# A change to a kernel

A Trainium2 kernel in Tile. Each change is traced through the code before it is run; then its result is given, and at the end why.

## The inputs

From the reference program:

~~~python
D_MODEL = 1024
BATCH = 1
SEQ = 1024
DEPTH = 2
GRID_W = 64
CTX_LEN = 256
HEAD_DIM = 64
GLA_HEADS = 4
NA_HEADS = 6
SWA_HEADS = 6
SWA_KV_HEADS = 2
GLA_W = GLA_HEADS * HEAD_DIM
NA_W = NA_HEADS * HEAD_DIM
SWA_W = SWA_HEADS * HEAD_DIM
SWA_KV_W = SWA_KV_HEADS * HEAD_DIM
MIX_WIDTH = GLA_W + NA_W + SWA_W
GLA_RANK = 16
GLA_TAU = 16.0
GLA_CHUNK = 64
NA_KH = 8
NA_KW = 16
NA_QW = 16
NA_CB = NA_KW + NA_QW
SWA_WINDOW = 128
SWA_BLOCK = 128
ROPE_THETA = 10000.0
NORM_EPS = 1e-6
D_FF = -(-8 * D_MODEL // (3 * 256)) * 256
IN_SPLITS = (GLA_W, GLA_W, GLA_W, GLA_W, GLA_RANK, GLA_RANK, NA_W, NA_W, NA_W, SWA_W, SWA_KV_W, SWA_KV_W)
IN_WIDTH = sum(IN_SPLITS)
kernel_name = 'hybrid_parallel_head_groups_dit'
_drawn_inputs = setup_inputs
def setup_inputs(seed: int = 0) -> dict:
    key = jax.random.key(seed)
    ks = jax.random.split(key, 24)
    f32 = jnp.float32
    D = D_MODEL
    def nrm(k, shape, s):
        return jax.random.normal(k, shape, f32) * s
    return {
        'x': nrm(ks[0], (BATCH, SEQ, D), 1.0),
        'c': nrm(ks[1], (BATCH, D), 1.0),
        'ctx': nrm(ks[2], (BATCH, CTX_LEN, D), 1.0),
        'c_ctx': nrm(ks[3], (D,), 1.0),
        'w_mod': nrm(ks[4], (DEPTH, D, 6 * D), 0.5 * D ** -0.5),
        'b_mod': nrm(ks[5], (DEPTH, 6 * D), 0.02),
        'norm_mix': 1.0 + nrm(ks[6], (DEPTH, D), 0.05),
        'norm_ffn': 1.0 + nrm(ks[7], (DEPTH, D), 0.05),
        'w_in': nrm(ks[8], (DEPTH, D, IN_WIDTH), D ** -0.5),
        'gla_wa2_f': nrm(ks[9], (DEPTH, GLA_RANK, GLA_W), GLA_RANK ** -0.5),
        'gla_ba_f': nrm(ks[10], (DEPTH, GLA_W), 0.5),
        'gla_wa2_b': nrm(ks[11], (DEPTH, GLA_RANK, GLA_W), GLA_RANK ** -0.5),
        'gla_ba_b': nrm(ks[12], (DEPTH, GLA_W), 0.5),
        'gla_norm': 1.0 + nrm(ks[13], (DEPTH, GLA_W), 0.05),
        'na_rpb': nrm(ks[14], (DEPTH, NA_HEADS, 2 * NA_KH - 1, 2 * NA_KW - 1), 0.1),
        'swa_sink': nrm(ks[15], (DEPTH, SWA_HEADS), 0.5),
        'w_out': nrm(ks[16], (DEPTH, MIX_WIDTH, D), MIX_WIDTH ** -0.5),
        'w_gate': nrm(ks[17], (DEPTH, D, D_FF), D ** -0.5),
        'w_up': nrm(ks[18], (DEPTH, D, D_FF), D ** -0.5),
        'w_down': nrm(ks[19], (DEPTH, D_FF, D), D_FF ** -0.5),
        'final_norm': 1.0 + nrm(ks[20], (D,), 0.05),
    }
def setup_inputs(seed=0):
    import zlib
    import numpy as np
    out = dict(_drawn_inputs(seed))
    spreads = {}
    factors = {'norm_mix': 3.772,
     'gla_wa2_f': 3.36,
     'gla_wa2_b': 3.295,
     'gla_norm': 7.884,
     'na_rpb': 8.0,
     'swa_sink': 8.0,
     'norm_ffn': 6.167}
    for name, (base, spread) in spreads.items():
        noise = np.random.default_rng([zlib.crc32(name.encode()), seed]).standard_normal(out[name].shape)
        drawn = base * np.exp(spread * noise) if base else spread * noise
        out[name] = jnp.asarray(drawn.astype(out[name].dtype))
    for name, factor in factors.items():
        out[name] = (out[name] * factor).astype(out[name].dtype)
    return out
~~~

## The kernel

This version passes the check below. Parts that the changes do not touch are left out, as marked.

~~~python
import math
from contextlib import ExitStack
import numpy as np
import concourse.bass as bass
import concourse.tile as tile
from concourse import mybir
from concourse.masks import make_identity
from concourse._compat import with_exitstack
F32 = mybir.dt.float32
F32R = mybir.dt.float32r
I32 = mybir.dt.int32
AF = mybir.ActivationFunctionType
ALU = mybir.AluOpType
AX = mybir.AxisListType
# ... lines 15 to 17 left out
KD = 8
T = 1024
C = 256
N = T + C
DEPTH = 2
# ... lines 23 to 26 left out
B0, B1, BC = (0, 512), (512, 512), (1024, 256)
KR = (4, 16)
RP_H, RP_W = 23, 63
def host_constants():
    f = np.float32
    t = np.arange(T)
    row = (t // 64).astype(f)
# ... lines 34 to 76 left out
def hybrid_layers(ctx: ExitStack, tc: tile.TileContext, A, K, out):
    nc = tc.nc
    V, S, G, PE, SY = nc.vector, nc.scalar, nc.gpsimd, nc.tensor, nc.sync
    cst = ctx.enter_context(tc.tile_pool(name="cst", bufs=1))
    big = ctx.enter_context(tc.tile_pool(name="big", bufs=1))
    wp = ctx.enter_context(tc.tile_pool(name="wp", bufs=1))
    wk = ctx.enter_context(tc.tile_pool(name="wk", bufs=1))
    sm = ctx.enter_context(tc.tile_pool(name="sm", bufs=8))
    ps = ctx.enter_context(tc.tile_pool(name="ps", bufs=1, space=PSUM))
    dr = ctx.enter_context(tc.tile_pool(name="dr", bufs=1, space=DRAM))
    uid = [0]
    def nm(s):
        uid[0] += 1
        return f"{s}_{uid[0]}"
# ... lines 91 to 94 left out
    def t_w2(s, shape=(128, 512), dt=F32):
        return wk.tile(list(shape), dt, tag="w2", name=nm(s), bufs=6)
    def t_ev(s):
        return wk.tile([128, 512], F32, tag="ev", name=nm(s), bufs=3)
    def t_rt(s):
        return wk.tile([128, 112], F32, tag="rt", name=nm(s), bufs=2)
    def t_p(s):
        return wk.tile([128, 640], F32, tag="p5", name=nm(s), bufs=4)
    def p_a(s):
        return ps.tile([128, 512], F32, tag="pa", name=nm(s), bufs=2)
    def p_b(s):
        return ps.tile([128, 512], F32, tag="pb", name=nm(s), bufs=3)
    def p_c(s):
        return ps.tile([128, 512], F32, tag="pc", name=nm(s), bufs=3)
# ... lines 109 to 120 left out
    rows = t_w2("rows", (128, 128))
# ... lines 122 to 132 left out
    pv = cst.tile([128, 64], F32, name="pv")
    bmT = cst.tile([128, 96], F32, name="bmT")
# ... lines 135 to 137 left out
    sT = cst.tile([128, KD, 32], F32, name="sT")
# ... lines 139 to 151 left out
    modT = [cst.tile([128, 2, 48], F32, name=f"modT{l}") for l in range(DEPTH)]
    av = [cst.tile([128, 2, 2, 8], F32, name=f"av{l}") for l in range(DEPTH)]
# ... lines 154 to 159 left out
    xD = [dr.tile([128, KD, N], F32, name=f"xD{l}") for l in range(DEPTH)]
# ... lines 161 to 171 left out
    def t_raw(name, shape, dt=F32):
        return wp.tile(shape, dt, tag="wr", name=nm(name), bufs=2)
    def run(gen):
        for _ in gen:
            pass
    def merge(a, b, na, nb, drain=True):
        live = [True, True]
        while live[0] or (drain and live[1]):
# ... lines 180 to 192 left out
        h = wp.tile(shape, F32R, tag="wx", name=nm(name + "h"), bufs=8)
        S.activation(h, raw, AF.Copy)
        l = wp.tile(shape, F32R, tag="wx", name=nm(name + "l"), bufs=8)
# ... lines 196 to 218 left out
    def mod_vectors(l, w):
        for v in range(2):
            V.scalar_tensor_tensor(av[l][:, w, v], modT[l][:, v, 24 * w + 8:24 * w + 16], 1.0,
                                   pv[:, 16 + 16 * w + 8 * l:24 + 16 * w + 8 * l], ALU.add, ALU.mult)
    def modulation_first(l):
        acc = p_a("mod")
# ... lines 225 to 236 left out
        tp = p_a("modt")
# ... lines 238 to 246 left out
    def modulation(l, u0, u1, alloc, bank):
        def fetch(i):
            u, q = u0 + i // 4, i % 4
            if u == u1:
                return None
            rv = alloc().rearrange("p (k f) -> p k f", k=2)
            G.dma_start(rv, A["w_mod"][l, 256 * q:256 * q + 256, 512 * u:512 * u + 512]
                        .rearrange("(k p) f -> p k f", p=128))
            return rv
        ahead = fetch(0)
        yield
        for u in range(u0, u1):
            mac = wk.tile([128, 128], F32, tag="mac", name=nm("mac"), bufs=1)
            for q in range(4):
                rv, ahead = ahead, fetch(4 * (u - u0) + q + 1)
                acc = bank("mod")
                for k in range(2):
                    for j in range(4):
                        PE.matmul(acc[32 * j:32 * j + 32, 0:128], sT[:, 2 * q + k, :], rv[:, k, 128 * j:128 * j + 128],
                                  start=(k == 0), stop=(k == 1), tile_position=(0, 32 * j))
                if q == 0:
                    V.tensor_copy(mac, acc[:, 0:128])
                else:
                    V.tensor_tensor(mac, mac, acc[:, 0:128], ALU.add)
                yield
            tp = bank("modt")
            PE.transpose(tp[:, 0:128], mac, ident)
            for v in range(2):
                V.tensor_tensor(modT[l][:, v, 4 * u:4 * u + 4],
                                tp[:, 0:128].rearrange("p (j r) -> p j r", r=32)[:, :, v],
                                bmT[:, 48 * l + 4 * u:48 * l + 4 * u + 4], ALU.add)
            if u == 3 or u == 9:
                mod_vectors(l, u // 6)
            yield
    def square_sums(x, blks):
        ss = {}
        def add(k, blk):
# ... lines 284 to 295 left out
    def token_rstd(ss, n):
# ... lines 297 to 299 left out
        rq = small("rq", 8)
# ... lines 301 to 328 left out
    def block_rstd(ss, blk):
        rq = token_rstd(ss[blk[0]], blk[1])
# ... lines 331 to 382 left out
    def gla(l, hh, hl, ctx_out, before, given):
# ... lines 384 to 417 left out
        for o, n in blks:
            tp = p_b("zt")
# ... lines 420 to 454 left out
        def chain():
            state = [[None, None], [None, None]]
            for d, blk, visit in ((0, BC, 0), (1, BC, 1), (0, B0, 0), (1, B1, 0), (0, B1, 1), (1, B0, 1)):
                for p in range(2):
                    state[p][d] = yield from gla_block(l, p, d, blk, visit, qT[p], kT[p], oT[p], vtile,
                                                       state[p][d], ctx_out or blk is not BC)
        def finish():
            fb = blks if ctx_out else blks[1:]
            pb = p_b("gms")
            for p in range(2):
                for o, n in fb:
                    sq = t_w2("osq")
                    S.activation(sq[:, :n], oT[p][:, o:o + n], AF.Square)
                    for j in range(n // 128):
                        c = 2 * (10 * p + o // 128 + j)
                        PE.matmul(pb[:, c:c + 2], sq[:, 128 * j:128 * j + 128], bones, start=True, stop=True)
# ... lines 471 to 473 left out
            for p in range(2):
                gn = pv[:, 56 + 2 * l + p:57 + 2 * l + p]
                for o, n in fb:
                    nt, c = n // 128, 2 * (10 * p + o // 128)
                    sg = t_w2("sg")
                    SY.dma_start(sg[:, :n], sgD[l][p][:, o:o + n])
                    bc = t_w2("bc")
                    V.tensor_copy(bc[:, :n].rearrange("p (j c) -> p j c", c=64),
                                  fq[:, c:c + 2 * nt].unsqueeze(2).to_broadcast([128, 2 * nt, 64]))
                    tp = p_c("fqt")
                    for j in range(nt):
                        PE.transpose(tp[:, 128 * j:128 * j + 128], bc[:, 128 * j:128 * j + 128], ident)
                    ov = oT[p][:, o:o + n]
                    V.scalar_tensor_tensor(ov, ov, gn, tp[:, :n], ALU.mult, ALU.mult)
                    G.tensor_tensor(ov, ov, sg[:, :n], ALU.mult)
# ... lines 489 to 491 left out
    def gla_block(l, p, d, blk, visit, qT, kT, oT, vtile, st_in, full):
        o, n = blk
        nt, nch = n // 128, n // 64
        la = t_w2("lac")
        SY.dma_start(la[:, :n], laD[l][2 * p + d][:, o:o + n])
        bp = p_b("bp")
        for j in range(nt):
            PE.matmul(bp[:, j * 128:(j + 1) * 128], la[:, j * 128:(j + 1) * 128], tri[:, d, :], start=True, stop=True)
# ... lines 500 to 503 left out
        if full:
            qi, ki = t_w2("qi"), t_w2("ki")
            S.activation(qi[:, :n], bp[:, :n], AF.Exp, scale=1.0 / 16)
            V.tensor_tensor(qi[:, :n], qi[:, :n], qT[:, o:o + n], ALU.mult)
            S.activation(ki[:, :n], bp[:, :n], AF.Exp, scale=-1.0 / 16)
            V.tensor_tensor(ki[:, :n], ki[:, :n], kT[:, o:o + n], ALU.mult)
        bl = small("bl", 8)
        V.tensor_copy(bl[:, :nch], bv[:, :, last])
        ke = t_w2("ke")
        V.tensor_tensor(ke[:, :n].rearrange("p (a b) -> p a b", b=64),
                        bl[:, :nch].unsqueeze(2).to_broadcast([128, nch, 64]), bv, ALU.subtract)
        S.activation(ke[:, :n], ke[:, :n], AF.Exp, scale=1.0 / 16)
        V.tensor_tensor(ke[:, :n], ke[:, :n], kT[:, o:o + n], ALU.mult)
        yield
        tp = p_b("ket")
        for j in range(nt):
            PE.transpose(tp[:, j * 128:(j + 1) * 128], ke[:, j * 128:(j + 1) * 128], ident)
        kx = t_w2("kx")
        V.tensor_copy(kx[:, :n], tp[:, :n])
# ... lines 523 to 525 left out
        for c in range(nch):
            r = 64 * (c % 2)
            t = o // 128 + c // 2
            for h in range(2):
                PE.matmul(csv(c)[64 * h:64 * h + 64],
# ... lines 531 to 534 left out
        sx = wk.tile([128, 7, 64], F32, tag="sx", name=nm("sx"), bufs=2)
        st_out = wk.tile([128, 64], F32, tag="gst", name=nm("gst"), bufs=6)
        enter, cur = {}, st_in
        for i, c in enumerate(order):
            nxt = st_out if i == nch - 1 else sx[:, i, :]
            enter[c] = cur
            if cur is None:
                V.tensor_copy(nxt, csv(c))
            else:
                V.scalar_tensor_tensor(nxt, cur, dec[:, c:c + 1], csv(c), ALU.mult, ALU.add)
# ... lines 545 to 548 left out
        at = [p_c("at"), p_c("at")]
        for c in range(nch):
            for h in range(2):
                cv = slice(c * 64, (c + 1) * 64)
                PE.matmul(at[h][64 * (c % 2):64 * (c % 2) + 64, (c // 2) * 64:(c // 2) * 64 + 64],
# ... lines 554 to 557 left out
        def onto(h, c0, n, lhsT, rhs, row):
            PE.matmul(op[64 * h:64 * h + 64, c0:c0 + n], lhsT, rhs, start=first[h], stop=True,
                      tile_position=(row, 64 * h), skip_group_check=True)
            first[h] = False
        for c in range(nch):
            if enter[c] is not None:
# ... lines 564 to 567 left out
        for t0 in range(0, nt, 2):
            am = t_w2("am")
            G.memset(am, 0.0)
            for h in range(2):
                for r in range(2):
                    V.copy_predicated(
                        am[64 * r:64 * r + 64].rearrange("p (j h b) -> p h j b", h=2, b=128)[:, h, :, 64 * r:64 * r + 64],
                        tri[64 * r:64 * r + 64, d, 64 * r:64 * r + 64].bitcast(I32).unsqueeze(1).to_broadcast([64, 2, 64]),
# ... lines 576 to 585 left out
        V.tensor_tensor(oT[:, o:o + n], op[:, :n], oT[:, o:o + n], ALU.add)
        return st_out
    def store_parts(dst, src, o, n, scale, grid=False):
        hi, lo = t_ev("hi"), t_ev("lo")
        hr, lr = hi.bitcast(F32R), lo.bitcast(F32R)
        if grid:
            S.activation(hr.rearrange("p (n r c) -> p r n c", r=8, c=16),
                         src.rearrange("p (r n c) -> p r n c", n=4, c=16), AF.Copy, scale=scale)
            for i in range(4):
                lv, hv = [t[:, 128 * i:128 * i + 128].rearrange("p (r c) -> p r c", c=16) for t in (lr, hi)]
                V.scalar_tensor_tensor(lv, src.rearrange("p (r c) -> p r c", c=64)[:, :, 16 * i:16 * i + 16], scale, hv,
                                       ALU.mult, ALU.subtract)
        else:
            S.activation(hr[:, :n], src[:, :n], AF.Copy, scale=scale)
            V.scalar_tensor_tensor(lr[:, :n], src[:, :n], scale, hi[:, :n], ALU.mult, ALU.subtract)
        SY.dma_start(dst[0][:, o:o + n], hi[:, :n])
        SY.dma_start(dst[1][:, o:o + n], lo[:, :n])
    def swa_proj(l, hh, hl, ctx_out):
        w_in = A["w_in"][l]
        for g in range(2):
            ws = wtok(w_in, ((2208 + 192 * g, 192), (2592 + 64 * g, 64), (2720 + 64 * g, 64)), (2, 3) if g == 0 else ())
            for o, n in (BC, B0, B1):
                sts = []
                for j in range(n // 128):
                    t = o // 128 + j
                    pt = p_a("swp")
# ... lines 612 to 615 left out
                    st = t_p("swst")
                    with tc.high_priority(600):
                        tm = t_ev("swtm")
                        S.activation(tm[:, 256:320], pt[:, 256:320], AF.Copy)
                        SY.dma_start(vswD[l][t * 128:(t + 1) * 128, 64 * g:64 * g + 64], tm[:, 256:320])
                        if o < 1024:
# ... lines 622 to 624 left out
                            V.tensor_tensor(st[:, 0:256].rearrange("p (h c) -> p h c", c=32),
                                            pt[:, 0:256].rearrange("p (h c) -> p h c", c=32),
                                            rt[:, 0:32].unsqueeze(1).to_broadcast([128, 8, 32]), ALU.mult)
                            V.tensor_tensor(m4, rev(pt, 32, [[64, 4], [-32, 2], [1, 32]]),
                                            rt[:, 32:96].rearrange("p (a c) -> p a c", a=2).unsqueeze(1)
                                            .to_broadcast([128, 4, 2, 32]), ALU.mult)
                            G.tensor_tensor(st[:, 0:256], st[:, 0:256], tm[:, 0:256], ALU.add)
# ... lines 632 to 635 left out
                    sts.append(st)
                    yield
                for i in range(1 if o == 1024 and not ctx_out else 0, 2):
                    tt = p_a("tab")
                    for j, st in enumerate(sts):
                        PE.transpose(tt[:, j * 128:(j + 1) * 128], st[:, 128 * i:128 * i + 128], ident)
                    with tc.high_priority(600):
                        store_parts(swD[l][2 * g + i], tt, o, n, qsc if i else -0.125)
    def nv_proj(l, hh, hl):
        w_in = A["w_in"][l]
        ws = wtok(w_in, ((1824, 384),), (3,))
        for t in range(10):
            pt = p_a("nvp")
            proj_tok(ws, hh, hl, t, pt, 0, 384)
            ev = t_ev("nvev")
# ... lines 651 to 654 left out
    def nqk_proj(l, hh, hl, ctx_out):
        w_in = A["w_in"][l]
        for p in range(3):
            for qk in range(2):
                w = wcols(w_in, 1056 + 384 * qk + 128 * p)
                for blk in (BC, B0, B1):
                    o, n = blk
                    if blk is BC and qk == 0 and not ctx_out:
                        continue
                    pt = p_a("nqk")
                    proj_T(w, hh, hl, blk, pt)
                    store_parts(naD[l][2 * p + qk], pt, o, n, 1.0 if qk else -0.125, qk == 0 and blk is not BC)
# ... lines 667 to 678 left out
    def qk(dst, q, k, qs, ks):
        PE.matmul(dst, qs(q), ks(k[0]), start=True, stop=False)
        line[:] = [PE.matmul(dst, qs(q), ks(k[1]), start=False, stop=True)]
    def softmax_pair(nl, emit_loc, emit_ctx, bias, nsk, m, sums):
        sc = p_c("sc")
        pr = [t_p("P") if nsk is not None else wp.tile([128, 640], F32, tag="wx", name=nm("P"), bufs=8)
              for _ in range(2)]
# ... lines 686 to 688 left out
        for i in range(2 if nl else 0):
            sl.append(p_c("sl"))
            emit_loc(i, sl[i][:, 0:nl])
        for i in range(2):
            V.tensor_scalar(pr[i][:, nl:nl + 256], sc[:, i * 256:(i + 1) * 256], 1.0,
                            BIG if nsk is None else nsk[:, i:i + 1], ALU.mult, ALU.min, accum_out=m[:, i:i + 1])
            if nl:
                V.tensor_tensor_reduce(out=pr[i][:, 0:nl], in0=sl[i][:, 0:nl], in1=bias(i), scale=1.0,
                                       scalar=m[:, i:i + 1], op0=ALU.add, op1=ALU.min, accum_out=m[:, i:i + 1])
        for i in range(2):
            P = pr[i][:, 0:nl + 256]
            exps[:] = [S.activation(P, P, AF.Exp, bias=m[:, i:i + 1], scale=-1.0, accum_out=sums[:, i:i + 1])]
        return pr
    exps, line = [], []
# ... lines 703 to 707 left out
    def turn_pair(pr, nck, banks):
        res = []
        for g, c in enumerate(range(0, nck, 2)):
            w = min(2, nck - c)
            tp = banks[g]("ptp")
            for cc in range(w):
                for i in range(2):
                    line[:] = [PE.transpose(tp[:, (cc * 2 + i) * 128:(cc * 2 + i + 1) * 128],
                                            pr[i][:, (c + cc) * 128:(c + cc + 1) * 128], ident)]
            pT = t_w2("pT")
            if c >= 2:
                S.activation(pT[:, :w * 256], tp[:, :w * 256], AF.Copy)
            else:
                V.tensor_copy(pT[:, :w * 256], tp[:, :w * 256])
            res.append(pT)
        return res
    def pv_pair(pT, nck, vfun, op):
        for c in range(nck):
            for i in range(2):
                o = ((c % 2) * 2 + i) * 128
                line[:] = [PE.matmul(op[64 * i:64 * i + 64], vfun(i, c), pT[c // 2][:, o:o + 128],
                                     start=(c == 0), stop=(c == nck - 1), tile_position=(0, 64 * i))]
    def denominators(mins, sums, nt, nsk=None, grid=False):
        bc = t_w2("bc")
        n = 128 * nt
        rr = small("rr", 8)
        if nsk is not None:
            e = small("e", 8)
            V.tensor_tensor(e[:, :2 * nt].rearrange("p (j h) -> p j h", h=2),
                            mins[:, :2 * nt].rearrange("p (j h) -> p j h", h=2),
                            nsk.unsqueeze(1).to_broadcast([128, nt, 2]), ALU.subtract)
            S.activation(e[:, :2 * nt], e[:, :2 * nt], AF.Exp)
            V.tensor_tensor(sums[:, :2 * nt], sums[:, :2 * nt], e[:, :2 * nt], ALU.add)
        V.reciprocal(rr[:, :2 * nt], sums[:, :2 * nt])
        V.tensor_copy(bc[:, :n].rearrange("p (j c) -> p j c", c=64),
                      rr[:, :2 * nt].unsqueeze(2).to_broadcast([128, 2 * nt, 64]))
        rt = p_b("rrt")
        for j in range(nt):
            PE.transpose(rt[:, 128 * j:128 * j + 128], bc[:, 128 * j:128 * j + 128], ident)
        ys = t_w2("ys")
# ... lines 748 to 753 left out
    def normalised(ys, op, nt, grid=False):
# ... lines 755 to 759 left out
        V.tensor_tensor(dst, dst, num, ALU.mult)
    def pipeline(tiles):
        late = []
        def step(scores=None):
            if scores is None or len(late) == 2:
                turns, values = late.pop(0)
# ... lines 766 to 771 left out
        for scores, turns, values in tiles:
            step(scores)
            late.append((turns, values))
            yield
        while late:
            step()
    def swa_mix(l, ctx_out):
# ... lines 779 to 782 left out
        def tile(pair, qs, nsk, b, i, jt, nt, box):
            lo, hi = (max(i - 1, 0), min(i + 2, 8)) if i < 8 else (0, 0)
            m0 = 128 * (lo - i + 1) if i < 8 else 0
            cks = list(range(lo, hi)) + [8, 9]
            nl = 128 * (hi - lo)
            def qsl(x):
                return x[:, i * 128:(i + 1) * 128]
            def scores():
                if jt == 0:
                    box["m"], box["sums"] = small("m", 8), small("sums", 8)
                box[jt] = softmax_pair(
                    nl,
                    lambda a, dst: qk(dst, qs[a], ks[pair[a][0]], qsl, lambda x: x[:, lo * 128:hi * 128]),
                    lambda a, dst: qk(dst, qs[a], ks[pair[a][0]], qsl, lambda x: x[:, T:N]),
                    lambda a: swam[:, m0:m0 + nl], nsk,
                    box["m"][:, 2 * jt:2 * jt + 2], box["sums"][:, 2 * jt:2 * jt + 2])
            def vf(a, c):
                o = cks[c] * 128 + 64 * pair[a][0]
                return vsw[:, o:o + 64]
            def turns():
                box[jt] = turn_pair(box[jt], len(cks), (p_b, p_b, p_b))
                if jt == nt - 1:
                    box["ys"] = denominators(box["m"], box["sums"], nt, nsk)
            def values():
                if jt == 0:
                    box["op"] = p_b("swo")
                op = box["op"]
                pv_pair(box[jt], len(cks), vf, op[:, 128 * jt:128 * jt + 128])
                if jt == nt - 1:
                    ys = box["ys"]
                    normalised(ys, op, nt)
                    for a in range(2):
                        r0 = 640 + 64 * (3 * pair[a][0] + pair[a][1])
                        G.dma_start(yD[l][b][r0:r0 + 64, :], ys[64 * a:64 * a + 64, :128 * nt])
            return scores, turns, values
        def tiles():
            for pair in (((0, 0), (0, 1)), ((1, 0), (1, 1)), ((0, 2), (1, 2))):
# ... lines 820 to 822 left out
                for b, grp in enumerate(((0, 1, 2, 3), (4, 5, 6, 7), (8, 9))[:3 if ctx_out else 2]):
                    box = {}
                    for jt, i in enumerate(grp):
# ... lines 826 to 830 left out
    def na_mix(l, ctx_out):
# ... lines 832 to 834 left out
        def tile(p, qs, ks, half, n, nt, gms, vw, box):
            ctx_tile = half == 2
            def qsl(x):
                o = T + 128 * n if ctx_tile else (4 * half + n) * 128
                return x[:, o:o + 128]
            def ksl(x):
                return x[:, 0:T].rearrange("p (r c) -> p r c", c=64)[:, 4 * half:4 * half + 12, CS[n]:CS[n] + 32]
            def scores():
                if n == 0:
                    box["m"], box["sums"] = small("m", 8), small("sums", 8)
                box[n] = softmax_pair(
                    0 if ctx_tile else 384,
                    lambda j, dst: qk(dst, qs[j], ks[j], qsl, ksl),
                    lambda j, dst: qk(dst, qs[j], ks[j], qsl, lambda x: x[:, T:N]),
                    lambda j: gms[j][:, PAT[n] * 384:(PAT[n] + 1) * 384],
                    None, box["m"][:, 2 * n:2 * n + 2], box["sums"][:, 2 * n:2 * n + 2])
            def vf(a, c):
                if c < 3 and not ctx_tile:
                    o = ((n % 2) * 4 + half + c) * 128 + 64 * a
                    return vw[n // 2][:, o:o + 64]
                o = (c if ctx_tile else c - 3) * 384 + 128 * p + 64 * a
                return vctx[:, o:o + 64]
            def turns():
                box[n] = turn_pair(box[n], 2 if ctx_tile else 5, (p_a, p_a, p_b))
                if n == nt - 1:
                    box["ys"] = denominators(box["m"], box["sums"], nt, grid=not ctx_tile)
            def values():
                if n == 0:
                    box["op"] = p_b("nao")
                op = box["op"]
                pv_pair(box[n], 2 if ctx_tile else 5, vf, op[:, n * 128:(n + 1) * 128])
                if n == nt - 1:
                    normalised(box["ys"], op, nt, grid=not ctx_tile)
                    G.dma_start(yD[l][half][256 + 128 * p:384 + 128 * p, :], box["ys"][:, :128 * nt])
            return scores, turns, values
        def tiles():
            for p in range(3):
# ... lines 872 to 884 left out
                for i in range(2):
                    gt = t_raw("gt", [128, 16, 48])
# ... lines 887 to 892 left out
                    gts.append(gt)
                for half in range(2):
                    gms = []
                    for i in range(2):
# ... lines 897 to 899 left out
                        for pi in range(3):
                            v = gm[:, pi * 384:(pi + 1) * 384].rearrange("p (a b) -> p a b", b=32)
                            G.tensor_tensor(v, v, rev(gts[i], (15 - a0) * 48 + 47 - PCOL[pi], [[-48, 12], [-1, 32]]),
                                            ALU.add)
                        gms.append(gm)
# ... lines 905 to 908 left out
    def out_proj(l, blks):
        yh, yl = [t_h("yh") for _ in range(KD)], [t_h("yl") for _ in range(KD)]
        x = [t_s("x") for _ in range(KD)]
        nn = N if len(blks) == 3 else T
        for k in range(KD):
            SY.dma_start(x[k][:, :nn], xD[l][:, k, :nn])
        ss, add = square_sums(x, blks)
        with tc.issue_after(exps[0].ins):
            S.preload_act_table(AF.Silu)
        def part(grp):
            for o, n in grp:
                for k in range(KD):
                    r = t_w2("yr")
# ... lines 922 to 924 left out
            for m in range(KD):
                w = wcols(A["w_out"][l], 128 * m)
                for o, n in grp:
                    pt = either(p_a, p_c, "op")
                    proj_T(w, yh, yl, (o, n), pt)
                    v = 1 if o == 1024 else 0
                    V.scalar_tensor_tensor(x[m][:, o:o + n], pt[:, :n], modT[l][:, v, 16 + m:17 + m],
                                           x[m][:, o:o + n], ALU.mult, ALU.add)
                    add(m, (o, n))
                    G.dma_start(xmD[m][:, o:o + n], x[m][:, o:o + n])
                yield
        run(part(blks[:-1]))
        def norms():
            for blk in blks[:-1]:
                rs = block_rstd(ss, blk)
                yield
                r = rs()
                for k in range(KD):
                    xv = x[k][:, blk[0]:blk[0] + blk[1]]
                    if blk == BC:
                        modulate(l, 1, xv, r[:, :C], k, yh, yl, blk, False)
                    else:
                        scaled(l, xv, r, k, yh, yl, blk)
                    yield
        run(merge(part(blks[-1:]), norms(), 1, 2))
        return x, yh, yl, block_rstd(ss, blks[-1])
    def scaled(l, xv, rs, k, hh, hl, blk):
        o, n = blk
        b = modT[l][:, 0, 24 + k:25 + k]
        V.scalar_tensor_tensor(xv, xv, av[l][:, 1, 0, k:k + 1], rs[:, :n], ALU.mult, ALU.mult)
        parts(xv, b, (hh[k][:, o:o + n], hl[k][:, o:o + n]))
    def parts(v, b, dst):
        S.activation(dst[0], v, AF.Identity, bias=b)
        V.scalar_tensor_tensor(dst[1], v, b, dst[0].bitcast(F32), ALU.add, ALU.subtract)
    def t_x(s, dt=F32R):
        return wp.tile([128, 2, 512], dt, tag="wx", name=nm(s), bufs=8)
# ... lines 961 to 963 left out
    def token_sums(l, x, yh, yl, rs, ops, ctx_too):
# ... lines 965 to 969 left out
        db = sm.tile([128, 4], F32, tag="db", name=nm("db"), bufs=1)
        V.tensor_tensor(db, modT[l][:, 0, 28:32], modT[l][:, 0, 24:28], ALU.subtract)
        r = rs()
        a = av[l][:, 1, 0]
        def scale(kk):
            xv = half(x[kk], 1)
            V.scalar_tensor_tensor(xv, xv, a[:, kk:kk + 1], r, ALU.mult, ALU.mult)
        def low(v, b, dst):
            V.scalar_tensor_tensor(dst[1], v, b, dst[0].bitcast(F32), ALU.add, ALU.subtract)
# ... lines 979 to 988 left out
        b2 = [modT[l][:, 0, 28 + k:29 + k] for k in range(4)]
        for k in range(4):
# ... lines 991 to 994 left out
            ops["t3"][k] = whole(t_s("t3", F32R) if k == 0 else t_x("t3"))
            parts(v12, db[:, k:k + 1], ops["t3"][k])
        yield
        for k in range(4):
            t1, v22, v21 = half(x[k], 0), half(x[k + 4], 1), half(x[k + 4], 0)
            V.tensor_tensor(t1, v22, t1, ALU.subtract)
            if ctx_too:
                V.tensor_tensor(v21, v21, t1, ALU.subtract)
                ops["t2"][k] = whole(t_s("t2", F32R) if k else t_x("t2"))
# ... lines 1004 to 1021 left out
    def gates_seven(l, x, yh, yl, rs, ctx_too):
# ... lines 1023 to 1029 left out
        def load(f, name, i):
            t = t_raw("wr", [128, KD, 128])
# ... lines 1032 to 1035 left out
        def made(v):
            t = t_x("ws")
# ... lines 1038 to 1040 left out
        def weights():
# ... lines 1042 to 1045 left out
            for j, (f, name) in enumerate(jobs):
# ... lines 1047 to 1051 left out
                s1, s2, s3 = t_w2("s1"), t_w2("s2"), t_w2("s3")
                G.tensor_tensor(s1, a21, a22, ALU.add)
# ... lines 1054 to 1063 left out
        feed = weights()
        ready = [next(feed) for _ in range(3)]
        def take():
            w = ready.pop(0)
            new = next(feed, None)
            if new is not None:
                ready.append(new)
            return [[t.rearrange("p (k f) -> p k f", f=128)[:, k] for t in w] for k in range(4)]
        def product(i, bank, start):
            w, b = take(), ops[order[i]]
            for k in range(4):
                for q, (p, m) in enumerate(((0, 0), (0, 1), (1, 0))):
                    pieces = b[k][m] if isinstance(b[k][m], list) else [b[k][m]]
                    n = 512 // len(pieces)
                    for c, v in enumerate(pieces):
                        PE.matmul(bank[:, n * c:n * c + n], w[k][p], v, start=(start and k == 0 and q == 0),
                                  stop=(k == 3 and q == 2), skip_group_check=not start)
            return w
        def context(w, half, bank):
            for k in range(4):
                for q, (p, y) in enumerate(((0, yh), (0, yl), (1, yh))):
                    PE.matmul(bank[:, 0:C], w[k][p], y[4 * half + k][:, T:N], start=(half == 0 and k == 0 and q == 0),
                              stop=(half == 1 and k == 3 and q == 2))
        def context_done(j, i, bank):
            f = jobs[j][0] + i
            if j % 2 == 0:
                c = wk.tile([128, 7, 64], F32, tag="sx", name=nm("gc"), bufs=2)
# ... lines 1091 to 1093 left out
            c = t_ev("uc")[:, 0:C]
            V.tensor_tensor(c, gates.pop((j - 1, "c", i)), bank[:, 0:C], ALU.mult)
            SY.dma_start(aD[f][:, T:N], c)
        gates = {}
        def result(j, i):
            c = t_ev("us") if j % 2 else t_p("gs")[:, 0:512]
            gates[j, i] = c
            return c
        def done(j, i):
# ... lines 1103 to 1106 left out
            G.tensor_tensor(c, c, gates.pop((j - 1, i)), ALU.mult)
            SY.dma_start(aD[f + i // 2][:, 512 * (i % 2):512 * (i % 2) + 512], c)
            gates.pop((j, i))
        def first_sum(j, pa, pb):
            p1 = t_w2("p1")
            S.activation(p1, pa, AF.Copy)
            V.tensor_tensor(result(j, 0), p1, pb, ALU.add)
# ... lines 1114 to 1124 left out
        sums = token_sums(l, x, yh, yl, rs, ops, ctx_too)
        held = {}
        for j in range(2):
            held[j] = first_products(j, p_a("q1"), p_b("q2"))
            first_sum(j, *held[j])
            if j == 0:
                next(sums)
        held[2] = first_products(2, p_c("q1"), p_b("q2"))
        next(sums)
        if early == 4:
            held[3] = first_products(3, p_b("q1"), p_b("q2"))
        run(sums)
        for j in range(len(jobs)):
            if j < early:
                pa, pb = held.pop(j)
            else:
                pa, pb = first_products(j, p_a("q1"), p_b("q2"))
# ... lines 1142 to 1145 left out
            p5 = t_w2("p5")
            S.activation(p5, pc, AF.Copy)
            product(3, pd, True)
            c22 = result(j, 3)
            S.activation(c22, pd, AF.Copy)
            product(4, pa, False)
            u2 = t_w2("u2")
            S.activation(u2, pa, AF.Copy)
            G.tensor_tensor(p5, p5, u2, ALU.add)
            G.tensor_tensor(c22, c22, p5, ALU.add)
            done(j, 3)
            product(5, pc, False)
            V.tensor_tensor(result(j, 1), u2, pc, ALU.add)
            done(j, 1)
            if ctx_too:
                bank = p_b("qc")
                context(take(), 0, bank)
            w = product(6, pd, False)
            if ctx_too:
                context(w, 1, bank)
# ... lines 1166 to 1207 stand in the diff
            for f0 in range(0, NF, KD):
                nf = min(KD, NF - f0)
                r = t_raw("wr", [128, KD, 128])
                SY.dma_start(r[:, 0:nf], A["w_down"][l][128 * f0:128 * (f0 + nf), 128 * m:128 * m + 128]
                             .rearrange("(k p) f -> p k f", p=128))
                w = split(r[:, 0:nf], "wd", [128, nf, 128])
                for f in range(f0, f0 + nf):
                    for q, (i, b) in enumerate(((0, 0), (0, 1), (1, 0))):
                        PE.matmul(pt[:, 0:n], w[i][:, f - f0, :], hs[f][b], start=(f == 0 and q == 0),
                                  stop=(f == NF - 1 and q == 2))
        def take(f, o, n, dst):
            r = t_w2("ar")[:, 0:n]
# ... lines 1220 to 1246 stand in the diff
            for f in range(NF):
                t = (t_h if f < 16 else t_s)("ha", F32R)
                hs.append(take(f, o, 512, [t[:, 0:512], t[:, 512:1024]]))
            xs = []
            for i in range(3):
# ... lines 1252 to 1258 stand in the diff
            if f % 2 == 0:
                t = t_x("hc").rearrange("p a b -> p (a b)") if f < 8 else t_s("hc", F32R)
            o = 512 * (f % 2)
            hs.append(take(f, T, C, [t[:, o:o + C], t[:, o + C:o + 2 * C]]))
        hh, hl = [t_h("hh") for _ in range(KD)], [t_h("hl") for _ in range(KD)]
        def norms():
            for rq, (o, n) in zip(rqs, (B0, B1)):
                rs = across(rq, n)
                for k in range(KD):
                    xv = t_w2("xn")
                    G.dma_start(xv, xD[l + 1][:, k, o:o + n])
                    modulate(l + 1, 0, xv, rs, k, hh, hl, (o, n), False)
                    if k % 2:
                        yield
        xs = []
# ... lines 1274 to 1290 stand in the diff
                t = (t_h if f < 16 else t_s)("ha", F32R)
                r = t_w2("ar")
                G.dma_start(r, aD[f][:, o:o + 512])
                hs.append([t[:, 0:512], t[:, 512:1024]])
                halve(hs[f], r)
        def sums(m, pts):
            for f0 in range(0, NF, KD):
                nf = min(KD, NF - f0)
                r = t_raw("wr", [128, KD, 128])
                SY.dma_start(r[:, 0:nf], A["w_down"][l][128 * f0:128 * (f0 + nf), 128 * m:128 * m + 128]
                             .rearrange("(k p) f -> p k f", p=128))
                w = split(r[:, 0:nf], "wd", [128, nf, 128])
                if len(pts) == 1:
                    product(pts[0], w, f0, nf)
                else:
                    kept.append((w, f0, nf))
        def product(span, w, f0, nf):
            pt, c0, n = span
            for f in range(f0, f0 + nf):
                for q, (i, b) in enumerate(((0, 0), (0, 1), (1, 0))):
                    PE.matmul(pt[:, 0:n], w[i][:, f - f0, :], hs[f][b][:, c0:c0 + n],
                              start=(f == 0 and q == 0), stop=(f == NF - 1 and q == 2))
        def rows(o):
            res = []
            for m in range(KD):
                if m >= 4:
                    xm = t_p("xm")[:, 0:512]
                elif m % 2 == 0:
                    t = t_s("xm")
                    xm = t[:, 0:512]
                else:
                    xm = t[:, 512:1024]
                SY.dma_start(xm, xmD[m][:, o:o + 512])
                res.append(xm)
            return res
        def add(x, m, span):
            pt, c0, n = span
            V.scalar_tensor_tensor(x[m][:, c0:c0 + n], pt[:, 0:n], modT[l][:, 0, 40 + m:41 + m],
                                   x[m][:, c0:c0 + n], ALU.mult, ALU.add)
        hs, kept = [], []
        hidden(0)
        x0 = rows(0)
        for m in range(KD):
            span = (either(p_a, p_b, "pd"), 0, 512)
            sums(m, [span])
            add(x0, m, span)
        hs.clear()
        hidden(512)
        spans = []
        for m in range(2):
            spans.append((p_a("pd"), 0, 512))
            sums(m, spans[m:])
            for j in range(2):
                final_block(x0, gain, (256 * m + 128 * j, 128))
        x1 = rows(512)
        for m in range(2):
            add(x1, m, spans[m])
        tops = []
        for m in range(2, KD - 1):
            span = (p_a("pd"), 0, 512)
            sums(m, [span])
            add(x1, m, span)
            if m == 4:
                tops = [final_top(x1, 128 * j, (p_c if j < 3 else p_b)("ft")) for j in range(4)]
        spans = [(p_a("pd"), 256 * i, 256) for i in range(2)]
        sums(KD - 1, spans)
        for i in range(2):
            for w in kept:
                product(spans[i], *w)
            add(x1, KD - 1, spans[i])
            for j in (2 * i, 2 * i + 1):
                final_rest(x1, gain, 128 * j, 512, tops[j], p_b("ft"))
    def final_half(x, t0, i, tp, sq):
        for k in range(4):
            PE.transpose(tp[:, k * 128:(k + 1) * 128], x[4 * i + k][:, t0:t0 + 128], ident)
        S.activation(t_ev("fj"), tp, AF.Square, accum_out=sq[:, i:i + 1])
    def final_top(x, t0, tp):
        sq = small("fs", 8)
        final_half(x, t0, 0, tp, sq)
        return tp, sq
    def final_rest(x, gain, t0, base, top, tp):
        tp, sq = [top[0], tp], top[1]
        final_half(x, t0, 1, tp[1], sq)
        fr = sq[:, 2:3]
        V.tensor_tensor(fr, sq[:, 0:1], sq[:, 1:2], ALU.add)
        inverse_root(fr, fr, 1.0 / D, 1)
        fo = wp.tile([128, D], F32, tag="wx", name=nm("fo"), bufs=8)
        for i in range(2):
            V.scalar_tensor_tensor(fo[:, 512 * i:512 * i + 512], tp[i], fr, gain[:, 512 * i:512 * i + 512],
                                   ALU.mult, ALU.mult)
        SY.dma_start(out[0, base + t0:base + t0 + 128, :], fo)
    def final_block(x, gain, blk, base=0):
        for t0 in range(blk[0], blk[0] + blk[1], 128):
            final_rest(x, gain, t0, base, final_top(x, t0, p_b("ft")), p_c("ft"))
    def first_load(blk):
# ... lines 1386 to 1389 left out
        for j in range(nt):
# ... lines 1391 to 1394 left out
            S.activation(t_w2("junk", (128, D), mybir.dt.bfloat16), r, AF.Square, accum_out=sq[:, j:j + 1])
            raws.append(r)
        inverse_root(sq[:, :nt], sq[:, :nt], 1.0 / D, nt)
        return raws, across(sq, n)
    def first_turn(blk, raws, k, dst):
        n = blk[1]
        tp = p_b("xt")
        for j in range(n // 128):
            PE.transpose(tp[:, j * 128:(j + 1) * 128], raws[j][:, k * 128:(k + 1) * 128], ident)
        S.activation(dst, tp[:, :n], AF.Copy)
        SY.dma_start(xD[0][:, k, blk[0]:blk[0] + n], dst)
        return tp[:, :n]
    ctx_raws, ctx_rs = first_load(BC)
    ctx_x = [t_s("xc") for _ in range(2)]
    def ctx_part(k):
        return ctx_x[k // 4][:, (k % 4) * C:(k % 4 + 1) * C]
    for k in range(KD):
        first_turn(BC, ctx_raws, k, ctx_part(k))
    modulation_first(0)
    for l in range(DEPTH):
        ctx_out = l < DEPTH - 1
        blks = (BC, B0, B1) if ctx_out else (B0, B1)
        if l == 0:
            hh, hl = [t_h("hh") for _ in range(KD)], [t_h("hl") for _ in range(KD)]
            def first_context():
                for k in range(KD):
                    modulate(0, 0, ctx_part(k), ctx_rs[:, :C], k, hh, hl, BC, k % 2 == 1)
            held = {}
            def first_fetch(blk):
                held[blk] = first_load(blk)
            def first_norm(blk):
                raws, rs = held[blk]
                for k in range(KD):
                    xt = first_turn(blk, raws, k, t_p("xe")[:, :blk[1]])
                    modulate(0, 0, xt, rs[:, :blk[1]], k, hh, hl, blk, False)
            given = [wcols(A["w_in"][0], c0, e) for c0, e in ((256, G), (0, G))]
            first_context()
            first_fetch(B0)
            before = {(B0[0], 0): [lambda: first_norm(B0)], (B0[0], 1): [lambda: first_fetch(B1)],
                      (B1[0], 0): [lambda: first_norm(B1)], (B1[0], 1): [load_constants, lambda: prep(0)]}
        else:
# ... lines 1436 to 1442 stand in the diff
        run(merge(seq(finish(), swa_mix(l, ctx_out)), proj, 1, 1))
        run(na_mix(l, ctx_out))
        x, hh, hl, rs = out_proj(l, blks)
        gates_seven(l, x, hh, hl, rs, ctx_out)
        if ctx_out:
            hh, hl, last_norm = down_next(l)
        else:
            gain = t_s("gain")[:, 0:D]
            SY.dma_start(gain, A["final_norm"].rearrange("(o d) -> o d", o=1).broadcast_to([128, D]))
            down_blocks(l, gain)
_INS = ['x', 'c', 'ctx', 'c_ctx', 'w_mod', 'b_mod', 'norm_mix', 'norm_ffn', 'w_in', 'gla_wa2_f', 'gla_ba_f',
        'gla_wa2_b', 'gla_ba_b', 'gla_norm', 'na_rpb', 'swa_sink', 'w_out', 'w_gate', 'w_up', 'w_down', 'final_norm']
_OUTS = [((1, 1024, 1024), 'float32')]
def kernel(**inputs):
    import numpy as _np
    import concourse.bacc as _bacc
    import concourse.tile as _tile
    from concourse import mybir as _mybir
    from concourse.bass_utils import run_bass_kernel_spmd as _run
# ... lines 1462 to 1472 left out
    for i, (shape, dtype) in enumerate(_OUTS):
        dt = _mybir.dt.from_np(_np.dtype(dtype))
        outs.append(nc.dram_tensor(f"out_{i}_dram", shape, dt, kind="ExternalOutput").ap())
# ... lines 1476 to 1480 left out
~~~

## The check

Each version is built for the chip and then run in the instruction-level simulator with its race detector on. The run must end, and the outputs must be finite and agree with the reference within bounds. A version can fail by a data race, a semaphore race, a deadlock, NaN or inf, wrong values, a read of memory that it has not written, or a refusal by the build. The simulator fills memory that was never written with NaN and refuses most reads of bytes that still belong to an earlier tile. Tile gives a tile its slot at its first write; tiles of one tag take their slots in the order in which the code first writes them, while other ready work may be reordered; a deadlock over slots is found when the kernel is built. The race detector takes semaphore waits and drains, with what follows from them, as order. Queue order serves between TensorE's matmuls and transposes, except in the row-tile case below; on another engine it does not order a compute instruction's write after an earlier compute instruction's read, whatever the distance. It also counts as data races, when nothing orders them, two engines on one PSUM bank and 32-partition quadrant, reads included; two matmuls from different row tiles of one tiling mode into one bank and quadrant; and two Pool instructions in which different Q7 cores both read or both write the same 16 partitions, the cores being counted from each operand's start partition. A wait on an engine's compute instruction covers its earlier compute instructions. Most reads of SBUF or PSUM bytes last written under another tensor's name are refused, padding included.

## Change 1, to the kernel above

~~~diff
--- before.py
+++ after.py
@@ -1166,42 +1166,55 @@
                 context_done(j, 1, bank)
             V.tensor_tensor(result(j, 2), u2, pd, ALU.add)
             done(j, 2)
-    def modulation_behind(l):
-        part = wk.tile([128, 7, 64], F32, tag="sx", name=nm("mpart"), bufs=2).rearrange("p a b -> p (a b)")[:, 0:384]
-        V.memset(part, 0.0)
-        pv4 = part.rearrange("p (v b) -> p v b", v=2)
-        for u in range(12):
-            acc = t_x("macc", F32)
-            nv = 2 if u < 4 else 1
-            for k in range(KD):
-                r = t_ev("wm")
+    def modulation_behind(l, u0, u1, row, sums, wide, ahead):
+        nu, nv = u1 - u0, 2 if u0 == 0 else 1
+        part = wk.tile([128, 128], F32, tag="mac", name=nm("mpart"), bufs=1)
+        pv4 = part[:, 0:16 * nu * nv].rearrange("p (v b) -> p v b", v=nv)
+        todo = [(u, k) for u in range(u0, u1) for k in range(KD)]
+        def rows():
+            for u, k in todo:
+                r = row("wm")[:, 0:512]
                 G.dma_start(r, A["w_mod"][l, 128 * k:128 * k + 128, 512 * u:512 * u + 512])
+                yield r
+        feed, ready, acc = rows(), [], None
+        for u, k in todo:
+            while len(ready) < ahead:
+                r = next(feed, None)
+                if r is None:
+                    break
+                ready.append(r)
+            r = ready.pop(0)
+            if k == 0:
+                acc = sums()
+            for v in range(nv):
+                if k == 0:
+                    V.tensor_scalar(acc[v], r, sT[:, k, v:v + 1], None, ALU.mult)
+                else:
+                    V.scalar_tensor_tensor(acc[v], r, sT[:, k, v:v + 1], acc[v], ALU.mult, ALU.add)
+            if k == KD - 1:
                 for v in range(nv):
-                    if k == 0:
-                        V.tensor_scalar(acc[:, v], r, sT[:, k, v:v + 1], None, ALU.mult)
-                    else:
-                        V.scalar_tensor_tensor(acc[:, v], r, sT[:, k, v:v + 1], acc[:, v], ALU.mult, ALU.add)
-                if k % 2:
-                    yield
-            for v in range(nv):
-                t = t_ev("mtr")
-                V.transpose(t, acc[:, v])
-                V.tensor_reduce(pv4[:, v, 16 * u:16 * u + 16], t.rearrange("p (b c) -> p b c", c=32),
-                                axis=AX.X, op=ALU.add)
-            yield
-        sel = t_ev("sel")
+                    t = wide("mtr")[:, 0:512]
+                    V.transpose(t, acc[v])
+                    V.tensor_reduce(pv4[:, v, 16 * (u - u0):16 * (u - u0) + 16],
+                                    t.rearrange("p (b c) -> p b c", c=32), axis=AX.X, op=ALU.add)
+            if k % 2:
+                yield
+        sel = wide("sel")[:, 0:512]
         V.memset(sel, 0.0)
         for g in range(4):
             r = slice(32 * g, 32 * g + 32)
             V.tensor_copy(rev(sel[r], 0, [[160, 4], [1, 32]]), ident[r, r].unsqueeze(1).to_broadcast([32, 4, 32]))
         tp = p_c("modt")
+        n = 4 * nu * nv
         for q in range(4):
-            PE.matmul(tp[:, 0:96], sel[:, 128 * q:128 * q + 128],
-                      part.rearrange("p (m q) -> p q m", q=4)[:, q], start=(q == 0), stop=(q == 3))
-        V.tensor_tensor(modT[l][:, :, 0:48], tp[:, 0:96].rearrange("p (v j) -> p v j", v=2),
-                        bmT[:, 48 * l:48 * l + 48].unsqueeze(1).to_broadcast([128, 2, 48]), ALU.add)
-        for w in range(2):
-            mod_vectors(l, w)
+            PE.matmul(tp[:, 0:n], sel[:, 128 * q:128 * q + 128],
+                      part[:, 0:4 * n].rearrange("p (m q) -> p q m", q=4)[:, q], start=(q == 0), stop=(q == 3))
+        V.tensor_tensor(modT[l][:, 0:nv, 4 * u0:4 * u1], tp[:, 0:n].rearrange("p (v j) -> p v j", v=nv),
+                        bmT[:, 48 * l + 4 * u0:48 * l + 4 * u1].unsqueeze(1).to_broadcast([128, nv, 4 * nu]), ALU.add)
+        w = 0 if u0 == 0 else 1
+        for v in range(nv):
+            V.scalar_tensor_tensor(av[l][:, w, v], modT[l][:, v, 24 * w + 8:24 * w + 16], 1.0,
+                                   pv[:, 16 + 16 * w + 8 * l:24 + 16 * w + 8 * l], ALU.add, ALU.mult)
         yield
     def down_next(l):
         def sums(m, hs, n, pt):
@@ -1220,27 +1233,32 @@
             G.dma_start(r, aD[f][:, o:o + n])
             halve(dst, r)
             return dst
-        def block(blk, hs, xs, aside):
+        def block(blk, hs, xs, aside, steps):
             o, n = blk
             v = 1 if blk == BC else 0
             ss = t_w2("ss")[:, 0:n]
             for m in range(KD):
                 SY.dma_start(xs[m], xmD[m][:, o:o + n])
+            for m in range(KD):
                 pt = either(p_a, p_b, "pd")
                 sums(m, hs, n, pt)
                 V.scalar_tensor_tensor(xs[m], pt[:, 0:n], modT[l][:, v, 40 + m:41 + m], xs[m], ALU.mult, ALU.add)
                 if blk != BC:
-                    SY.dma_start(xD[l + 1][:, m, o:o + n], xs[m])
+                    S.dma_start(xD[l + 1][:, m, o:o + n], xs[m])
                 if m == 0:
                     S.activation(ss, xs[m], AF.Square)
                 else:
                     sq = t_ev("sq")[:, 0:n]
                     S.activation(sq, xs[m], AF.Square)
                     V.tensor_tensor(ss, ss, sq, ALU.add)
-                for _ in range(4):
-                    next(aside, None)
+                if m in steps:
+                    for _ in range(steps[m]):
+                        next(aside, None)
             return token_rstd(ss, n)
-        aside = modulation_behind(l + 1)
+        def sums_of():
+            t = t_x("macc", F32)
+            return [t[:, 0], t[:, 1]]
+        aside = modulation_behind(l + 1, 0, 4, t_w2, sums_of, t_ev, 3)
         rqs = []
         for o in (0, 512):
             hs = []
@@ -1252,7 +1270,7 @@
                 t = t_s("xm")
                 xs += [t[:, 0:512], t[:, 512:1024]]
             xs += [t_p("xm")[:, 0:512] for _ in range(2)]
-            rqs.append(block((o, 512), hs, xs, aside))
+            rqs.append(block((o, 512), hs, xs, aside, {m: 2 for m in range(1, 6)}))
         run(aside)
         hs, t = [], None
         for f in range(NF):
@@ -1274,17 +1292,12 @@
         for i in range(4):
             t = t_p("xm")
             xs += [t[:, 0:C], t[:, C:2 * C]]
-        rq = block(BC, hs, xs, norms_first(norms()))
+        rq = block(BC, hs, xs, norms(), {m: 1 for m in range(KD)})
         def last():
             rs = across(rq, C)
             for k in range(KD):
                 modulate(l + 1, 0, xs[k], rs[:, 0:C], k, hh, hl, BC, False)
         return hh, hl, last
-    def norms_first(gen):
-        for i, _ in enumerate(gen):
-            yield
-            yield
-            yield
     def down_blocks(l, gain):
         def hidden(o):
             for f in range(NF):
@@ -1436,7 +1449,10 @@
             given = ()
             before = {(BC[0], 0): [last_norm], (BC[0], 1): [lambda: prep(1)]}
         chain, finish = gla(l, hh, hl, ctx_out, before, given)
-        rest = modulation(l, 4, 12, lambda: t_raw("wm", [128, 1024]), p_a) if l == 0 else iter(())
+        if l == 0:
+            rest = modulation(l, 4, 12, lambda: t_raw("wm", [128, 1024]), p_a)
+        else:
+            rest = modulation_behind(l, 4, 12, t_p, lambda: [t_p("macc")[:, 0:512]], t_ev, 2)
         proj = seq(swa_proj(l, hh, hl, ctx_out), nv_proj(l, hh, hl), nqk_proj(l, hh, hl, ctx_out))
         proj = merge(proj, rest, 2, 1)
         run(merge(chain(), proj, 1, 1, False))
~~~

### Trace

**Step 1. The hunks in order.**
- `modulation_behind` takes `u0, u1, row, sums, wide, ahead`. `part` moves from tag `sx` to tag `mac` ([128,128], bufs 1) without its memset. Rows come from `row`, accumulators from `sums`, and scratch from `wide`. The PSUM output stays `p_c("modt")`, now with `n = 4*nu*nv` columns.
- The tail writes `modT[l][:, 0:nv, 4*u0:4*u1]` and `av[l][:, w, v]` for v < nv only.
- `block` loads all `xs` first, stores `xD` from the scalar queue, and steps `aside` by the dict `steps`.
- `down_next` makes only u = 0..3, with rows in `w2` (bufs 6), accumulators in `wx` and scratch in `ev`.
- The two 512-token blocks step twice for m = 1..5. The context block steps `norms()` once per m. `norms_first` is gone.
- In layer 1, `rest` becomes `modulation_behind(l, 4, 12, t_p, lambda: [t_p("macc")[:, 0:512]], t_ev, 2)`. Rows and accumulator are both in tag `p5` (bufs 4), merged with `proj` at 2 to 1.

**Step 2. Is all of `part` written without the memset?** For u 0..3, nu = 4 and nv = 2, so `pv4` covers 16·4·2 = 128 columns, 64 per v. The reduce fills 16·(u−u0) onward, 16 columns per u, up to 64. For u 4..11, nu = 8 and nv = 1, again 128 columns. The matmul reads `part[:, 0:4*n]`: n = 32 gives 128 in both calls. Every byte is written first.

**Step 3. Column mapping.** With v outer, m = 4·nu·v + 4·(u−u0) + block group, and q is the inner 4. The output `tp[:, 0:n]` splits as `(v j)` with j = 4·nu, which fits `modT[..., 4*u0:4*u1]`: 0:16, then 16:48. The bias slice is 16 or 32 wide to match. `av` with w = 0 reads modT columns 8:16, present after the first call. With w = 1 it reads 32:40, present after the second. The v = 1 half of layer 1's columns 16:48 is not written. In the printed code `out_proj` reads v = 1 only for `o == 1024`, and layer 1's `blks` is `(B0, B1)`, so that block is absent.

**Step 4. Down-stage slots in `w2`.** `ss` holds one slot through a block and `aside` holds up to three rows. With six slots two remain for others. The first call has 32 (u,k) items and 16 yields, plus a final one. Two blocks of five m times two steps offer 20 steps, so `run(aside)` finds the rest done. `hs` loads use `ar` from `w2` between, each short-lived. No cycle shows in the printed lines.

**Step 5. The xD store on the scalar queue.** `norms()` reads `xD[l + 1]` by a DMA on G, and the write is now by S. The skill's DMA page says one queue does not order two DMAs and that the completion semaphore does. `xD` is a pool tile, so the dependency is tracked and a wait is placed whichever engine issues. This closes.

**Step 6. Who else holds `p5` in layer 1?** `swa_proj` does `st = t_p("swst")` for each j, then `sts.append(st)` and `yield`. Only after all j does it transpose. For B0, n = 512, so four `st` tiles are wanted live together, exactly the tag's four. Layer 0 survives because its `rest` draws from `t_raw`. Before the change layer 1's was `iter(())`. Question: can four `st` tiles coexist with `rest` in the same tag?

**Step 7. Run the merge by hand.** The body of `merge` is left out; it is called `merge(proj, rest, 2, 1)`, taken as two proj steps to one rest step.
- proj, proj: st8, st9 (BC).
- rest: `ahead` = 2 fetches r0 and r1; k = 0 writes `macc`; k = 1 fetches r2 and consumes r1; yield. r2 stays ready.
- proj, proj: BC's transposes (free st8, st9), then st0 and st1 of B0.
- rest: k = 2 fetches r3, k = 3 fetches r4; yield.
- proj, proj: st2, st3.
- rest: k = 4 fetches r5, and so on.

First-write order in `p5` is st8, st9, r0, r1, macc, r2, st0, st1, r3, r4, st2, st3, r5, r6, ...

When `macc` asks, st8, st9, r0 and r1 fill the tag. The BC transposes need no later `p5` tile, so ready work can free st8 and st9. That point is passable.

**Step 8. The ask of st3.** Rows up to r4 can be consumed into `macc`, because their V operations need nothing newer. So r3 and r4 give back slots. `macc` cannot: its last readers, `V.transpose(t, acc[v])` after k = 7, need r5, r6 and r7, first written after st3. Live are macc, st0, st1 and st2, which is 4 of 4.

**Step 9. Can st0 leave early?** It is read by transposes into `tt` for i = 0 and for i = 1, both from `p_a` with two banks. The `swp` bank `pt` of st3 comes before both and is held, since `V.tensor_tensor(st[:, 0:256]..., pt...)` cannot write st3. `tt` for i = 0 takes the other bank and cannot finish without st3's transpose. `tt` for i = 1 then has no bank, and st0 keeps its i = 1 reader. The cycle is: st3 waits for a `p5` slot; macc waits for r5..r7, queued behind st3; st0..st2 wait for `tt`, which waits for st3.

**Step 10. Does another alignment escape?** At a u boundary macc is free, but `ready` still holds the row of the next k = 0. Its reader writes the next `macc`, itself a `p5` tile first written after the four `st`. One slot is again held, giving five wanted of four. `rest` has 64 items and 32 steps, about 64 proj steps, while `swa_proj` yields 20 times, so all of it falls inside. A merge running proj whole first would avoid this, against its 2 to 1 arguments.

**Step 11. Remaining places.** `mac` is used once at a time. `ev` gives three slots; `mtr` and `sel` are transient. The matmul operands are fp32 in SBUF and the accumulator is PSUM, all legal.

**Step 12. Weighing.** The indices and coverage hold. The slot cycle in tag `p5` in layer 1 follows from tag order on any schedule and is met when the kernel is built, ahead of any simulated fault. The forecast is a deadlock over slots between `swst` and `macc` with its rows.

Verdict before the run: it deadlocks (chance of passing: 5 in 100).

### Result

The version deadlocked.

~~~text
DeadlockException: Deadlock detected!
Tile wt_3187_18534 (needed by I-18535, InstDMACopy from kernel.py::212) is waiting for a slot of tag 'wr' of pool 'wp' (bufs=2); all of that tag's slots are held by wt_3181_18518, wt_3184_18526.
Tile wth_3182_18522 (needed by I-18523, InstActivation from kernel.py::194) is waiting for a slot of tag 'wx' of pool 'wp' (bufs=8); all of that tag's slots are held by wth_3009_17607, wth_3012_17615, wth_3015_17623, wth_3018_17631, wtl_3010_17609, wtl_3013_17617, wtl_3016_17625, wtl_3019_17633.
Tile swst_3106_18083 (needed by I-18089, InstTensorTensor from kernel.py::625) is waiting for a slot of tag 'p5' of pool 'wk' (bufs=4); all of that tag's slots are held by macc_3051_17770, swst_3068_17843, swst_3085_17919, swst_3100_18029.
Tile tab_3127_18166 (needed by I-18167, InstMatmult from kernel.py::641) is waiting for a slot of tag 'pa' of pool 'ps' (bufs=2); all of that tag's slots are held by swp_3105_18058, tab_3124_18155.
Tile rt_3140_18275 (needed by I-18276, InstDMACopy from kernel.py::624) is waiting for a slot of tag 'rt' of pool 'wk' (bufs=2); all of that tag's slots are held by rt_3108_18087, rt_3133_18206.
If the tiles on a line above must be live at the same time, raise bufs= for their tag or give some of them another tag.
  line 1492, in kernel: with _tile.TileContext(nc, schedule_with_timeline_sim=True) as tc:
~~~

## Trying a fix

Steps 6 to 9 found this fault: the `p5` line has swst_3106 waiting behind macc_3051 and three `swst` tiles, and the `pa` line has tab_3127 waiting behind swp_3105 and tab_3124, the two banks of step 9.

~~~diff
--- before.py
+++ after.py
@@ -1205,5 +1205,5 @@
             r = slice(32 * g, 32 * g + 32)
             V.tensor_copy(rev(sel[r], 0, [[160, 4], [1, 32]]), ident[r, r].unsqueeze(1).to_broadcast([32, 4, 32]))
-        tp = p_c("modt")
+        tp = p_a("modt")
         n = 4 * nu * nv
         for q in range(4):
@@ -1453,5 +1453,5 @@
             rest = modulation(l, 4, 12, lambda: t_raw("wm", [128, 1024]), p_a)
         else:
-            rest = modulation_behind(l, 4, 12, t_p, lambda: [t_p("macc")[:, 0:512]], t_ev, 2)
+            rest = modulation_behind(l, 4, 12, lambda s: t_raw(s, [128, 512]), lambda: [t_ev("macc")], t_ev, 2)
         proj = seq(swa_proj(l, hh, hl, ctx_out), nv_proj(l, hh, hl), nqk_proj(l, hh, hl, ctx_out))
         proj = merge(proj, rest, 2, 1)
~~~

`p5` is left to the four `swst` tiles. Between steps one row stays in `wr`, as in layer 0, and at most two are live. `macc` takes one of three `ev` slots, leaving two for `hi` and `lo` of `store_parts`, and `mtr` joins it only briefly. `modt` moves to `pa`, where layer 0's stands, since `gla_block` may hold all `pc` banks over a yield. No space is added. The risk is a left-out `ev` use that needs a third slot. Chance of passing: 78 in 100.

The patched version passed the check.

The run confirms that rows in `wr` and `macc` in `ev` end the slot cycle; the patched version was not run on a chip. The patch cures the fault and keeps the split of `modulation_behind`; layer 1's rows now share two `wr` slots with the weight loads. That `gla_block` may hold every `pc` bank over a yield was a guess at left-out lines, and no run tested the move of `modt` to `p_a` alone.

## Why change 1 failed

The rule that decides the case comes from the stated check: tiles of one tag are first written in code order, so a tile that stays live while it waits for later tiles of its own tag needs a slot beyond all those held in between. Before the change, layer 1 had `iter(())` here, and layer 0 drew its rows from `t_raw`, so no side work took a `p5` slot beside `swst`.

On a chip. The build stops while the instructions are being ordered, so no program exists and nothing reaches a chip.

The trace in hindsight. Steps 6 to 9 decided it, and they hold.

Recounted: 128 columns of `part` in both calls, 64 items, 32 in-loop yields (33 with the last), 20 `swa_proj` yields, 17 `aside` steps against 20 offered.

Step 7 rested on the left-out body of `merge`, read as two to one. The first result settles that an accumulator is live across a block's four `swst`, though not the exact trip. Step 10's case of a held row at a u boundary was not run, and one detail of it does not hold at every u boundary on step 7's own order. There, at the second u boundary, the next `rest` turn falls between the second and third `st` of a block of four, so the next `macc` is first written after two `st` tiles, not after the four. At its ask those two and the two fetched rows already fill the tag, so `p5` is short of a slot all the same. The patched version takes both the rows and the accumulator out of `p5`, so its pass does not separate the two cases.

To carry over. When work interleaved with a producer is given that producer's pool tag, count the producer's peak of tiles live together plus every tile of the side work, accumulator or held row, whose last use waits for tiles of that tag first written later. Compare the sum with `bufs`.
